# A change to a kernel

A Trainium2 kernel in Tile for eight cores. Each change is traced through the code before it is run; then its result is given, and at the end why.

## The inputs

From the reference program:

~~~python
D_MODEL = 2048
BATCH = 1
SEQ = 256
DEPTH = 1
N_BRANCH = 3
NORM_EPS = 1e-6
POOL_WINDOWS = (2, 4, 8, 16)
POOL_GROUPS = 4
POOL_WIDTH = D_MODEL // 2
POOL_GROUP_DIM = POOL_WIDTH // POOL_GROUPS
SSM_INNER = D_MODEL
SSM_HEAD_DIM = 64
SSM_HEADS = SSM_INNER // SSM_HEAD_DIM
SSM_GROUPS = 4
SSM_HEADS_PER_GROUP = SSM_HEADS // SSM_GROUPS
SSM_STATE = 128
SSM_CONV = 4
SSM_CONV_DIM = SSM_INNER + 2 * SSM_GROUPS * SSM_STATE
SSM_CHUNK = 128
SC_WIDTH = D_MODEL // 2
SC_KERNEL = 3
IN_SPLITS = (POOL_WIDTH, POOL_WIDTH, SSM_INNER, SSM_CONV_DIM, SSM_HEADS, SC_WIDTH, SC_WIDTH, SC_WIDTH, SC_WIDTH, N_BRANCH * D_MODEL)
IN_PROJ_DIM = 2 * POOL_WIDTH + SSM_INNER + SSM_CONV_DIM + SSM_HEADS + 4 * SC_WIDTH + N_BRANCH * D_MODEL
kernel_name = 'hybrid_pool_ssd_shortconv_gated_merge'
_first_inputs = setup_float32
_narrow_inputs = setup_float32
~~~

The reference program's inputs, by name, type and shape, before any split over the cores:

~~~text
x: bfloat16 [1, 256, 2048]
norm_w: bfloat16 [1, 2048]
w_in: bfloat16 [1, 2048, 17440]
b_gate: bfloat16 [1, 6144]
pool_w: bfloat16 [1, 4, 256, 256]
pool_scale: bfloat16 [1, 1024]
ssm_conv_w: bfloat16 [1, 4, 3072]
ssm_conv_b: bfloat16 [1, 3072]
ssm_dt_bias: bfloat16 [1, 32]
ssm_a_log: bfloat16 [1, 32]
ssm_d: bfloat16 [1, 32]
ssm_norm_w: bfloat16 [1, 2048]
sc_conv_w: bfloat16 [1, 3, 1024]
w_br_pool: bfloat16 [1, 1024, 2048]
w_br_ssm: bfloat16 [1, 2048, 2048]
w_br_conv: bfloat16 [1, 1024, 2048]
w_out: bfloat16 [1, 2048, 2048]
final_norm_w: bfloat16 [2048]
~~~

## The kernel

This version passes the check below.

~~~python
import numpy as np
import ml_dtypes
from concourse import mybir, bass
ALL = ("core_a", "core_b", "hbm")
BF = mybir.dt.bfloat16
F32 = mybir.dt.float32
OP = mybir.AluOpType
AF = mybir.ActivationFunctionType
GROUPS = [list(range(8))]
EPS = 1e-6
WBUFS = 11
XCOLS = ((0, 512), (512, 512), (1024, 512), (1536, 256), (1792, 256))
AHEAD = 3
O_PU, O_PG, O_Z, O_X, O_B, O_C, O_DT = 0, 1024, 2048, 4096, 6144, 6656, 7168
O_CB, O_CC, O_CV, O_CG, O_GL = 7200, 8224, 9248, 10272, 11296
def input_shard_spec():
    col = (None, None, ALL)
    return {
        "pool_w": (None, ("core_a", "core_b"), None, None),
        "pool_scale": (None, ALL),
        "ssm_dt_bias": (None, ALL),
        "ssm_a_log": (None, ALL),
        "ssm_d": (None, ALL),
        "ssm_norm_w": (None, ALL),
        "sc_conv_w": col,
        "w_br_pool": col,
        "w_br_ssm": col,
        "w_br_conv": col,
        "w_out": col,
        "final_norm_w": (ALL,),
    }
def _tables():
    bf = ml_dtypes.bfloat16
    s = np.arange(256)[:, None]
    t = np.arange(256)[None, :]
    pm = np.zeros((4, 256, 256), np.float32)
    inv = np.zeros((4, 256), np.float32)
    for g, win in enumerate((2, 4, 8, 16)):
        cnt = np.minimum(np.arange(256) + 1, win)
        pm[g] = ((t - s >= 0) & (t - s < win)) - np.where(s == t, cnt[None, :], 0)
        inv[g] = 1.0 / cnt
    pm = pm.reshape(4, 2, 128, 256).transpose(0, 2, 1, 3)
    i = np.arange(128)[:, None]
    j = np.arange(128)[None, :]
    eye = (i == j).astype(np.float32)
    le = (i <= j).astype(np.float32)
    gt = (i > j).astype(np.float32)
    tri = np.concatenate([le, gt], axis=1)
    return np.ascontiguousarray(pm).astype(bf), inv, tri.astype(bf), eye.astype(bf)
def kernel(tc, ins, outs):
    nc = tc.nc
    V, S, G, T = nc.vector, nc.scalar, nc.gpsimd, nc.tensor
    pm_np, inv_np, tri_np, eye_np = _tables()
    pm_d = nc.inline_tensor(pm_np, name="pool_windows")
    inv_d = nc.inline_tensor(inv_np, name="pool_counts")
    tri_d = nc.inline_tensor(tri_np, name="masks16")
    eye_d = nc.inline_tensor(eye_np, name="eye16")
    x = ins["x"][0].rearrange("(t p) d -> p t d", p=128)
    with (
        tc.sbuf_pool(name="sb", bufs=1) as P,
        tc.sbuf_pool(name="wp", bufs=WBUFS) as WP,
        tc.psum_pool(name="mm", bufs=4) as MM,
        tc.psum_pool(name="ps", bufs=4) as PS,
    ):
        ident = P.tile([128, 128], BF, name="ident")
        S.dma_start(out=ident[:], in_=eye_d[:, :])
        prm = P.tile([16, 128], BF, name="prm")
        S.dma_start(out=prm[0:16, :], in_=ins["norm_w"][0].rearrange("(k c) -> k c", c=128))
        warm = P.tile([128, 512], BF, name="warm")
        V.memset(warm[:], 0.0)
        xt = P.tile([128, 2, 2048], BF, name="xt")
        for c0, n in XCOLS:
            nc.sync.dma_start(out=xt[:, :, c0 : c0 + n], in_=x[:, :, c0 : c0 + n])
        pid = nc.sync.partition_id()
        hb = pid % 2
        pg_ = nc.gpsimd.partition_id()
        gg = pg_ // 2
        hv = nc.vector.partition_id() % 2
        ht = nc.tensor.partition_id() % 2
        nwn = P.tile([128, 2, 8], F32, name="nwn")
        V.memset(nwn[:, bass.ds(hv, 1), :], 0.0)
        one = P.tile([128, 1], F32, name="one")
        V.memset(one[:], 1.0)
        eps = P.tile([128, 2], F32, name="eps")
        V.memset(eps[:], EPS)
        S.activation(one[:], one[:], AF.Sqrt)
        def sb(shape, dt, name):
            return P.tile(shape, dt, name=name)
        bc_r = sb([128, 2, 256], BF, "bc_r")
        ex_r = sb([128, 6, 256], BF, "ex_r")
        ssq_r = sb([128, 2], F32, "ssq_r")
        all_p = sb([128, 8, 2, 256], BF, "all_p")
        all_s = sb([128, 8, 2, 256], BF, "all_s")
        all_m = [[sb([128, 8, 128], BF, "all_m%d%d" % (h, a)) for a in range(2)] for h in range(2)]
        fin_v = [sb([128, 8, 256], BF, "fin_v%d" % h) for h in range(2)]
        fin_s = [sb([128, 8, 2], F32, "fin_s%d" % h) for h in range(2)]
        cst = sb([128, 256], BF, "cst")
        tri_le, tri_gt = cst[:, 0:128], cst[:, 128:256]
        flight = []
        def load(out, in_, counted=True):
            ins = nc.sync.dma_start(out=out, in_=in_)
            if counted and len(flight) >= AHEAD:
                tc.add_manual_dep(
                    ins.ins, flight[-AHEAD].ins.name,
                    mybir.DependencyInfo(mybir.DependencyClass.Sync, mybir.DependencyReason.DATA),
                    reason="loads in flight",
                )
            if counted:
                flight.append(ins)
        def rows_in(half, off, n, width=256, cols=None, tile=None, o=None):
            w = WP.tile([128, 8, width], BF, name="w", tag="w") if tile is None else tile
            o = hb if o is None else o
            row = o * 1024 if half == 0 else (1 - o) * 1024
            src = ins["w_in"][0, bass.ds(row, 1024), bass.ds(off, n)].rearrange("(k p) c -> p k c", p=128)
            dst = w[:] if cols is None else w[:, :, cols]
            load(dst, src, n > 4)
            return w
        w_u = sb([128, 8, 260], BF, "w_u")
        wdt = sb([128, 8, 4], BF, "wdt")
        rows_in(0, (pid // 2) * 256 + O_PU, 256, cols=slice(0, 256), tile=w_u)
        rows_in(0, pid * 4 + O_DT, 4, cols=slice(256, 260), tile=w_u)
        rows_in(1, pid * 4 + O_DT, 4, tile=wdt)
        nc.sync.dma_start(out=cst[:], in_=tri_d[:, :])
        nhalf = sb([128, 2], F32, "nhalf")
        V.memset(nhalf[:], -0.5)
        ones_b = sb([128, 1], BF, "ones_b")
        V.memset(ones_b[:], 1.0)
        ones_w = sb([128, 128], BF, "ones_w")
        V.memset(ones_w[:], 1.0)
        xpad = sb([128, 4, 259], BF, "xpad")
        V.memset(xpad[:, :, 0:3], 0.0)
        cvp = sb([128, 258], BF, "cvp")
        V.memset(cvp[:, 0:2], 0.0)
        def mid_loads():
            hp = sb([128, 12], BF, "hp")
            for q, name in enumerate(("ssm_dt_bias", "ssm_a_log", "ssm_d")):
                G.dma_start(out=hp[:, 4 * q : 4 * q + 4], in_=ins[name][0].partition_broadcast(128))
            cw, cb = ins["ssm_conv_w"][0], ins["ssm_conv_b"][0]
            cpr = sb([5, 4, 128], BF, "cpr")
            for src, rows in ((cw, slice(0, 4)), (cb.unsqueeze(0), slice(4, 5))):
                G.dma_start(
                    out=cpr[rows, 0:2, :], in_=src[:, bass.ds(pg_ * 256, 256)].rearrange("j (k c) -> j k c", c=128)
                )
                G.dma_start(
                    out=cpr[rows, 2:4, :],
                    in_=src[:, 2048:3072].rearrange("j (s g c) -> j s g c", s=2, g=4)[:, :, bass.ds(gg, 1), :].rearrange(
                        "j s o c -> j s (o c)"
                    ),
                )
            return hp, cpr
        def late_loads():
            prm2 = sb([8, 2, 128], BF, "prm2")
            G.dma_start(
                out=prm2[0:3, :, :],
                in_=ins["b_gate"][0].rearrange("(b n) -> b n", b=3)[:, bass.ds(pg_ * 256, 256)].rearrange(
                    "b (k c) -> b k c", c=128
                ),
            )
            G.dma_start(out=prm2[3:4, :, :], in_=ins["ssm_norm_w"].rearrange("o (k c) -> o k c", c=128))
            G.dma_start(out=prm2[4:7, 0, :], in_=ins["sc_conv_w"][0])
            G.dma_start(out=prm2[7:8, 0, :], in_=ins["pool_scale"][:, :])
            pm = sb([128, 2, 256], BF, "pm")
            G.dma_start(out=pm[:], in_=pm_d[bass.ds(gg, 1)].rearrange("o p a t -> (o p) a t"))
            inv = sb([128, 256], F32, "inv")
            G.dma_start(out=inv[:], in_=inv_d[bass.ds(gg, 1)].rearrange("o t -> (o t)").partition_broadcast(128))
            return prm2, pm, inv
        shared = [bc_r, ex_r, ssq_r, all_p, all_s, *all_m[0], *all_m[1], *fin_v, *fin_s]
        with tc.manual_schedule(), tc.collective(replica_groups=GROUPS, shared_outs=[t[:] for t in shared], sems=15) as cc:
            _body(tc, cc, ins, outs, locals())
def _body(tc, cc, ins, outs, L):
    nc = tc.nc
    V, S, G, T = nc.vector, nc.scalar, nc.gpsimd, nc.tensor
    P, WP, MM, PS, sb, rows_in, load = (L[k] for k in ("P", "WP", "MM", "PS", "sb", "rows_in", "load"))
    pid, hb, hv, ht = (L[k] for k in ("pid", "hb", "hv", "ht"))
    xt, prm, nwn = L["xt"], L["prm"], L["nwn"]
    ident, tri_le, tri_gt = L["ident"][:], L["tri_le"], L["tri_gt"]
    ones_w, eps, warm = L["ones_w"], L["eps"], L["warm"]
    ones_b, nhalf, xpad, cvp, wdt, w_u = (L[k] for k in ("ones_b", "nhalf", "xpad", "cvp", "wdt", "w_u"))
    bc_r, ex_r, ssq_r, all_p, all_s = (L[k] for k in ("bc_r", "ex_r", "ssq_r", "all_p", "all_s"))
    all_m, fin_v, fin_s = L["all_m"], L["fin_v"], L["fin_s"]
    def pair_send(dst, src, sem):
        for arm in tc.SwitchCoreId([mybir.EngineType.Pool], n=128):
            cc.remote_dma(
                dst, src(int(arm) & 1), remote_sem=cc.sems[sem], pid=arm.pa.pnc ^ 1, routing_id=arm.pa.rid,
                dma_engine_mask=0xFFFF,
            )
        cc.wait_inc(cc.sems[sem], 16, acquire=[dst])
    free = list(range(3, 15))
    def cast(dst, src, pattern):
        sem = cc.sems[free.pop(0)]
        inc = cc.remote_dma_broadcast_einops(dst[:], src[:], remote_sem=sem, repeat=pattern)
        cc.wait_inc(sem, inc, acquire=[dst[:]])
    wps = PS.tile([128, 512], F32, name="wps", tag="ps")
    for i in range(9):
        T.matmul(wps[:], warm[:, 0:128], warm[:], start=True, stop=True)
        if i == 5:
            prm_ps = PS.tile([128, 16], BF, name="prm_ps", tag="ps")
            T.transpose(prm_ps[:], prm[0:16, :], ident[0:16, 0:16])
    xw = sb([128, 16, 256], BF, "xw")
    nwT = sb([128, 16], F32, "nwT")
    ssx = sb([128, 2, len(XCOLS)], F32, "ssx")
    junk = sb([128, 2, 512], BF, "junk")
    def squares(q):
        c0, n = XCOLS[q]
        sl = slice(c0, c0 + n)
        S.activation(junk[:, 0, 0:n], xt[:, 0, sl], AF.Square, accum_out=ssx[:, 0, q : q + 1])
        V.scalar_tensor_tensor(
            junk[:, 1, 0:n], xt[:, 1, sl], 1.0, xt[:, 1, sl], OP.mult, OP.mult, accum_out=ssx[:, 1, q : q + 1]
        )
    def flip(k0, k1):
        for k in range(k0, k1):
            pool, tag = (MM, "mm") if k % 8 < 4 else (PS, "ps")
            tp = pool.tile([128, 256], BF, name="tp", tag=tag)
            o = ht if k < 8 else 1 - ht
            for h in range(2):
                T.transpose(tp[:, 128 * h : 128 * h + 128], xt[:, h, bass.ds(o * 1024 + 128 * (k % 8), 128)], ident)
            if k % 2 == 0 or k in (7, 11):
                V.tensor_scalar(xw[:, k, :], tp[:], nwT[:, k : k + 1], None, OP.mult)
            else:
                S.activation(xw[:, k, :], tp[:], AF.Copy, scale=nwT[:, k : k + 1])
    for q in range(3):
        squares(q)
        if q == 0:
            V.tensor_copy(nwn[:].rearrange("p h k -> p (h k)"), prm_ps[:])
            for j in range(2):
                o = hv if j == 0 else 1 - hv
                V.tensor_copy(nwT[:, 8 * j : 8 * j + 8], nwn[:, bass.ds(o, 1), :].rearrange("p o k -> p (o k)"))
    hp, cpr = L["mid_loads"]()
    flip(0, 8)
    squares(3)
    squares(4)
    rx = sb([128, 2], F32, "rx")
    V.reduce_sum(rx[:], ssx[:], axis=mybir.AxisListType.X)
    S.activation(rx[:], rx[:], AF.Sqrt, scale=1.0 / 2048, bias=eps[:, 0:1])
    flip(8, 12)
    V.reciprocal(rx[:], rx[:])
    rxd = sb([128, 2, 128], BF, "rxd")
    for h in range(2):
        V.tensor_scalar(rxd[:, h, :], ident, rx[:, h : h + 1], None, OP.mult)
    flip(12, 16)
    u_tok = sb([128, 2, 256], BF, "u_tok")
    dtr = sb([128, 2, 4], F32, "dtr")
    ps_u, ps_dt = [], []
    def u_half(h):
        ps = MM.tile([128, 260], F32, name="ps_u", tag="mm")
        for k in range(8):
            T.matmul(ps[:], xw[:, k, 128 * h : 128 * h + 128], w_u[:, k, :], start=k == 0, stop=k == 7)
        ps_u.append(ps)
    def dt_half(h):
        ps = PS.tile([128, 4], F32, name="ps_dt", tag="ps")
        for k in range(8):
            T.matmul(ps[:], xw[:, 8 + k, 128 * h : 128 * h + 128], wdt[:, k, :], start=k == 0, stop=k == 7)
        ps_dt.append(ps)
    u_half(0)
    u_half(1)
    ps_rx = PS.tile([128, 256], F32, name="ps_rx", tag="ps")
    for h in range(2):
        T.matmul(ps_rx[:, 128 * h : 128 * h + 128], ones_w[:], rxd[:, h, :], start=True, stop=True)
    rB = sb([128, 256], BF, "rB")
    V.tensor_copy(rB[:], ps_rx[:])
    rB2 = rB[:].unsqueeze(1).to_broadcast([128, 2, 256])
    for h in range(2):
        dt_half(h)
        V.scalar_tensor_tensor(dtr[:, h, :], ps_u[h][:, 256:260], rx[:, h : h + 1], hp[:, 0:4], OP.mult, OP.add)
        V.scalar_tensor_tensor(dtr[:, h, :], ps_dt[h][:], rx[:, h : h + 1], dtr[:, h, :], OP.mult, OP.add)
    for h in range(2):
        S.activation(u_tok[:, h, :], ps_u[h][:, 0:256], AF.Copy, scale=rx[:, h : h + 1])
    hT = sb([128, 16, 256], BF, "hT")
    def proj(ws, act):
        ps = MM.tile([128, 2, 256], F32, name="ps_p", tag="mm")
        for a in range(2):
            for k in range(16):
                T.matmul(
                    ps[:, a, :], ws[k // 8][:, k % 8, 128 * a : 128 * a + 128], act[:, k, :],
                    start=k == 0, stop=k == 15,
                )
        return ps
    def proj_half(w, act, mid=None):
        ps = MM.tile([128, 2, 256], F32, name="ps_h", tag="mm")
        for a in range(2):
            for k in range(8):
                T.matmul(ps[:, a, :], w[:, k, 128 * a : 128 * a + 128], act[:, k, :], start=k == 0, stop=k == 7)
            if a == 0 and mid:
                mid()
        return ps
    w_bc = rows_in(0, (pid // 2) * 128 + O_B, 128, cols=slice(0, 128))
    rows_in(0, (pid // 2) * 128 + O_C, 128, cols=slice(128, 256), tile=w_bc)
    w_x = [rows_in(kh, pid * 256 + O_X, 256) for kh in range(2)]
    t_ab = sb([128, 2, 4], F32, "t_ab")
    V.scalar_tensor_tensor(t_ab[:], dtr[:], -1.0, dtr[:], OP.mult, OP.max)
    ea = sb([128, 4], F32, "ea")
    S.activation(ea[:], hp[:, 4:8], AF.Exp)
    S.activation(t_ab[:], t_ab[:], AF.Exp, scale=-1.0)
    S.activation(t_ab[:], t_ab[:], AF.Ln, bias=1.0)
    tiny = sb([128, 8], F32, "tiny")
    S.activation(tiny[:].rearrange("p (a b) -> p a b", a=2), t_ab[:], AF.Tanh)
    ps_bc = proj_half(w_bc, xw)
    bc_s = sb([128, 2, 256], BF, "bc_s")
    V.tensor_tensor(bc_s[:], ps_bc[:], rB2, OP.mult)
    pair_send(bc_r[:], lambda h: bc_s[:], 0)
    prm2, pm, inv = L["late_loads"]()
    for k in (0, 4):
        V.tensor_tensor(hT[:, k : k + 4, :], xw[:, k : k + 4, :], rB[:].unsqueeze(1).to_broadcast([128, 4, 256]), OP.mult)
    for k in range(8, 16, 2):
        G.tensor_tensor(hT[:, k : k + 2, :], xw[:, k : k + 2, :], rB2, OP.mult)
    dt = sb([128, 2, 4], F32, "dt")
    V.scalar_tensor_tensor(dt[:], dtr[:], 0.0, t_ab[:], OP.max, OP.add)
    la = sb([128, 2, 4], F32, "la")
    for h in range(2):
        V.scalar_tensor_tensor(la[:, h, :], dt[:, h, :], -1.0, ea[:], OP.mult, OP.mult)
    la_h = sb([128, 2, 4], BF, "la_h")
    V.tensor_copy(la_h[:], la[:])
    la_l = sb([128, 2, 4], BF, "la_l")
    V.tensor_tensor(la_l[:], la[:], la_h[:], OP.subtract)
    xbc = sb([128, 4, 256], BF, "xbc")
    def conv_silu(blocks):
        acc = {i: sb([128, 256], F32, "cacc%d" % i) for i in blocks}
        tap = lambda i, j: prmT[:, i, j : j + 1]
        for i in blocks:
            S.activation(acc[i][:], xpad[:, i, 3:259], AF.Identity, bias=tap(i, 4), scale=tap(i, 3))
        for j in (2, 1, 0):
            for i in blocks:
                V.scalar_tensor_tensor(acc[i][:], xpad[:, i, j : j + 256], tap(i, j), acc[i][:], OP.mult, OP.add)
        return acc
    def silu(acc):
        for i in acc:
            th = sb([128, 256], BF, "cth%d" % i)
            S.activation(th[:], acc[i][:], AF.Tanh)
            V.scalar_tensor_tensor(xbc[:, i, :], th[:], 1.0, acc[i][:], OP.add, OP.mult)
    bT, cT = xbc[:, 2, :], xbc[:, 3, :]
    cps = PS.tile([128, 4, 8], BF, name="prm_ps3", tag="ps")
    for i in range(4):
        T.transpose(cps[:, i, 0:5], cpr[:, i, :], ident[0:5, 0:5])
    prmT = sb([128, 4, 5], F32, "prmT")
    V.tensor_scalar(prmT[:], cps[:, :, 0:5], 0.5, None, OP.mult)
    dskf = sb([128, 2], F32, "dskf")
    for e in range(2):
        V.tensor_copy(
            dskf[64 * e : 64 * e + 64, :],
            hp[64 * e : 64 * e + 64, 8:12].rearrange("p (a e) -> p e a", e=2)[:, e, :],
        )
    lg = sb([128, 2, 2, 4, 128], BF, "lg")
    lab = sb([128, 2, 4, 64], BF, "lab")
    for c in range(2):
        for v, src in enumerate((la_h, la_l)):
            V.tensor_tensor(
                lg[:, c, v], tri_gt.unsqueeze(1).to_broadcast([128, 4, 128]),
                src[:, c, :].unsqueeze(2).to_broadcast([128, 4, 128]), OP.mult,
            )
    for v, src in enumerate((la_h, la_l)):
        V.tensor_copy(lab[:, v], src[:, 1, :].unsqueeze(2).to_broadcast([128, 4, 64]))
    ps_x = proj(w_x, xw)
    V.tensor_tensor(xpad[:, 2:4, 3:259], bc_s[:], bc_r[:], OP.add)
    acb = conv_silu((2, 3))
    V.tensor_tensor(xpad[:, 0:2, 3:259], ps_x[:], rB2, OP.mult)
    acx = conv_silu((0, 1))
    silu(acb)
    dec = sb([128, 2, 4, 128], BF, "dec")
    for c in range(2):
        ps = PS.tile([128, 4, 128], F32, name="ps_seg", tag="ps")
        for e in range(4):
            for v in range(2):
                T.matmul(ps[:, e, :], lg[:, c, v, e, :], tri_le, start=v == 0, stop=v == 1)
        S.activation(dec[:, c], ps[:], AF.Exp)
    ps = PS.tile([128, 4], F32, name="ps_end", tag="ps")
    T.matmul(ps[:], tri_gt, la_h[:, 0, :], start=True, stop=False)
    T.matmul(ps[:], tri_gt, la_l[:, 0, :], start=False, stop=True)
    toend = sb([128, 4], F32, "toend")
    S.activation(toend[:], ps[:], AF.Exp)
    fs = sb([128, 2, 128], F32, "fs")
    ps = PS.tile([128, 2, 128], F32, name="ps_fs", tag="ps")
    for a in range(2):
        for v in range(2):
            T.matmul(
                ps[:, a, :], lab[:, v, 2 * a : 2 * a + 2, :].rearrange("p e c -> p (e c)"), tri_le,
                start=v == 0, stop=v == 1,
            )
    S.activation(fs[:], ps[:], AF.Exp)
    silu(acx)
    w_z = [rows_in(kh, pid * 256 + O_Z, 256) for kh in range(2)]
    ps_z = proj(w_z, hT)
    zs = sb([128, 2, 256], BF, "zs")
    zth = sb([128, 2, 256], BF, "zth")
    S.activation(zth[:], ps_z[:], AF.Tanh, scale=0.5)
    ex_s = sb([128, 2, 6, 256], BF, "ex_s")
    def half_block(i, off, mid=None):
        ps = proj_half(rows_in(0, (pid // 2) * 256 + off, 256), hT, mid)
        S.copy(ex_s[:, :, i, :], ps[:])
    pw = sb([128, 2, 256], BF, "pw")
    load(pw[:], ins["pool_w"][0, 0].rearrange("(k p) d -> p k d", p=128))
    dps = PS.tile([128, 2, 256], F32, name="dps", tag="ps")
    for a in range(2):
        for h in range(2):
            T.matmul(dps[:, a, :], u_tok[:, h, 128 * a : 128 * a + 128], pm[:, h, :], start=h == 0, stop=h == 1)
    half_block(0, O_CC)
    ps = PS.tile([128, 128], BF, name="ps_bt", tag="ps")
    T.transpose(ps[:], bT[:, 0:128], ident)
    btok = sb([128, 128], BF, "btok")
    S.copy(btok[:], ps[:])
    cbm = sb([128, 2, 128], BF, "cbm")
    for c in range(2):
        ps = PS.tile([128, 128], F32, name="ps_cb", tag="ps")
        sl = slice(128 * c, 128 * c + 128)
        T.matmul(ps[:], bT[:, sl], cT[:, sl], start=True, stop=True)
        V.tensor_tensor(cbm[:, c, :], ps[:], tri_le, OP.mult)
    mt = sb([128, 2, 4, 128], BF, "mt")
    for c in range(2):
        V.tensor_tensor(mt[:, c], dec[:, c], cbm[:, c, :].unsqueeze(1).to_broadcast([128, 4, 128]), OP.mult)
    xdt = sb([128, 2, 256], BF, "xdt")
    for c in range(2):
        ps = PS.tile([128, 256], BF, name="ps_xt", tag="ps")
        for a in range(2):
            T.transpose(ps[:, 128 * a : 128 * a + 128], xbc[:, a, 128 * c : 128 * c + 128], ident)
        V.tensor_tensor(
            xdt[:, c, :].rearrange("p (e c) -> p e c", e=4),
            ps[:].rearrange("p (e c) -> p e c", e=4),
            dt[:, c, :].unsqueeze(2).to_broadcast([128, 4, 64]),
            OP.mult,
        )
    xde = sb([128, 256], BF, "xde")
    G.tensor_tensor(
        xde[:].rearrange("p (e c) -> p e c", e=4),
        xdt[:, 0, :].rearrange("p (e c) -> p e c", e=4),
        toend[:].unsqueeze(2).to_broadcast([128, 4, 64]),
        OP.mult,
    )
    dT = sb([128, 2, 256], BF, "dT")
    V.tensor_tensor(dT[:], dps[:], inv[:].unsqueeze(1).to_broadcast([128, 2, 256]), OP.mult)
    V.scalar_tensor_tensor(zs[:], zth[:], 1.0, ps_z[:], OP.add, OP.mult)
    half_block(1, O_CV)
    yps = PS.tile([128, 2, 256], F32, name="yps", tag="ps")
    for d in range(2):
        for a in range(2):
            T.matmul(yps[:, d, :], pw[:, a, 128 * d : 128 * d + 128], dT[:, a, :], start=a == 0, stop=a == 1)
    S.copy(ex_s[:, :, 5, :], yps[:])
    ps = PS.tile([128, 256], F32, name="ps_st", tag="ps")
    T.matmul(ps[:], btok[:], xde[:], start=True, stop=True)
    prev = sb([128, 256], BF, "prev")
    S.copy(prev[:], ps[:])
    yz = sb([128, 2, 256], F32, "yz")
    ysq = sb([128, 2, 256], BF, "ysq")
    for a in range(2):
        ps = PS.tile([128, 256], F32, name="ps_y", tag="ps")
        for e in range(2):
            for c in range(2):
                T.matmul(
                    ps[64 * e : 64 * e + 64, 128 * c : 128 * c + 128],
                    xdt[:, c, 128 * a + 64 * e : 128 * a + 64 * e + 64],
                    mt[:, c, 2 * a + e, :],
                    start=True, stop=True,
                )
        V.scalar_tensor_tensor(yz[:, a, :], xbc[:, a, :], dskf[:, a : a + 1], ps[:], OP.mult, OP.add)
    def finish_scan():
        ps_o = PS.tile([128, 2, 128], F32, name="ps_o", tag="ps")
        for a in range(2):
            T.matmul(ps_o[:, a, :], prev[:, 128 * a : 128 * a + 128], cT[:, 128:256], start=True, stop=True)
        yo = sb([128, 2, 128], F32, "yo")
        V.tensor_tensor(yo[:], ps_o[:], fs[:], OP.mult)
        for a in range(2):
            V.tensor_tensor(yz[:, a, 128:256], yz[:, a, 128:256], yo[:, a, :], OP.add)
            V.tensor_tensor(yz[:, a, :], yz[:, a, :], zs[:, a, :], OP.mult)
            S.activation(ysq[:, a, :], yz[:, a, :], AF.Square)
    half_block(2, O_CB, finish_scan)
    pp = PS.tile([128, 2, 8], BF, name="prm_ps2", tag="ps")
    T.transpose(pp[:, 0, :], prm2[:, 0, :], ident[0:8, 0:8])
    T.transpose(pp[:, 1, 0:4], prm2[0:4, 1, :], ident[0:4, 0:4])
    prmT2 = sb([128, 2, 8], F32, "prmT2")
    V.tensor_scalar(prmT2[:, 0, :], pp[:, 0, :], 0.5, None, OP.mult)
    V.tensor_scalar(prmT2[:, 1, 0:4], pp[:, 1, 0:4], 0.5, None, OP.mult)
    V.tensor_copy(prmT2[:, :, 3], pp[:, :, 3])
    par = lambda a, q: prmT2[:, a, q : q + 1]
    half_block(3, O_CG)
    ps_q = PS.tile([128, 2], F32, name="ps_ssq", tag="ps")
    for h in range(2):
        for a in range(2):
            T.matmul(ps_q[:, h : h + 1], ysq[:, a, 128 * h : 128 * h + 128], ones_b[:], start=a == 0, stop=a == 1)
    ssq = sb([128, 2], F32, "ssq")
    V.tensor_copy(ssq[:], ps_q[:])
    pair_send(ssq_r[:], lambda h: ssq[:], 1)
    half_block(4, O_PG)
    pair_send(ex_r[:], lambda h: ex_s[:, 1 - h], 2)
    rg = sb([128, 2], F32, "rg")
    V.tensor_tensor(rg[:], ssq[:], ssq_r[:], OP.add)
    V.tensor_scalar(rg[:], rg[:], 1.0 / 512, 4 * EPS, OP.mult, OP.add)
    G.tensor_tensor(rg[:], rg[:], nhalf[:], OP.pow)
    rgd = sb([128, 2, 128], BF, "rgd")
    for h in range(2):
        V.tensor_scalar(rgd[:, h, :], ident, rg[:, h : h + 1], None, OP.mult)
    gt = sb([128, 3, 2, 256], BF, "gt")
    def gate(b):
        ps = proj([rows_in(kh, pid * 256 + O_GL + 2048 * b, 256) for kh in range(2)], hT)
        for a in range(2):
            S.activation(gt[:, b, a, :], ps[:, a, :], AF.Tanh, bias=par(a, b), scale=0.5)
    gate(0)
    ps_r = PS.tile([128, 256], F32, name="ps_r", tag="ps")
    for h in range(2):
        T.matmul(ps_r[:, 128 * h : 128 * h + 128], ones_w[:], rgd[:, h, :], start=True, stop=True)
    ex = sb([128, 6, 256], BF, "ex")
    own = ex_s[:, bass.ds(hv, 1)].rearrange("p o s t -> p (o s) t")
    V.tensor_tensor(ex[:, 3:6, :], own[:, 3:6, :], ex_r[:, 3:6, :], OP.add)
    V.tensor_tensor(ex[:, 0:3, :], own[:, 0:3, :], ex_r[:, 0:3, :], OP.add)
    gth = sb([128, 2, 256], BF, "gth")
    S.activation(gth[:], ex[:, 3:5, :], AF.Tanh, scale=0.5)
    gsl = sb([128, 2, 256], BF, "gsl")
    mix_p = sb([128, 2, 256], BF, "mix_p")
    sacc = sb([128, 256], F32, "sacc")
    V.tensor_tensor(cvp[:, 2:258], ex[:, 0, :], ex[:, 1, :], OP.mult)
    V.scalar_tensor_tensor(gsl[:], gth[:], 1.0, ex[:, 3:5, :], OP.add, OP.mult)
    V.tensor_scalar(sacc[:], cvp[:, 2:258], par(0, 6), None, OP.mult)
    V.scalar_tensor_tensor(mix_p[:, 0, :], ex[:, 5, :], par(0, 7), gsl[:, 1, :], OP.mult, OP.mult)
    V.tensor_tensor(gsl[:, 0, :], gsl[:, 0, :], ex[:, 2, :], OP.mult)
    for j in (1, 0):
        V.scalar_tensor_tensor(sacc[:], cvp[:, j : j + 256], par(0, 4 + j), sacc[:], OP.mult, OP.add)
    V.tensor_tensor(mix_p[:, 1, :], sacc[:], gsl[:, 0, :], OP.mult)
    cast(all_p, mix_p, "R p a f -> S p R a f")
    mix_s = sb([128, 2, 256], BF, "mix_s")
    for a in range(2):
        V.scalar_tensor_tensor(mix_s[:, a, :], yz[:, a, :], par(a, 3), ps_r[:], OP.mult, OP.mult)
    cast(all_s, mix_s, "R p a f -> S p R a f")
    gate(2)
    gate(1)
    S.activation(eps[:, 1:2], eps[:, 0:1], AF.Sqrt)
    def load_rows(src, n):
        ws = []
        for i in range(n):
            w = WP.tile([128, 8, 256], BF, name="w", tag="w")
            load(w[:], src[1024 * i : 1024 * i + 1024, :].rearrange("(k p) c -> p k c", p=128))
            ws.append(w)
        return ws
    w_brp = load_rows(ins["w_br_pool"][0], 1)
    w_brc = load_rows(ins["w_br_conv"][0], 1)
    w_brs = load_rows(ins["w_br_ssm"][0], 2)
    xres = sb([128, 2, 256], BF, "xres")
    x = ins["x"][0].rearrange("(t p) d -> p t d", p=128)
    load(xres[:], x[:, :, bass.ds(pid * 256, 256)])
    fnw = sb([128, 256], BF, "fnw")
    load(fnw[:], ins["final_norm_w"][:].partition_broadcast(128))
    w_o = load_rows(ins["w_out"][0], 2)
    for h in range(2):
        hs = slice(128 * h, 128 * h + 128)
        mg = sb([128, 2, 128], F32, "mg%d" % h)
        for b, w, i in ((0, w_brp, 0), (2, w_brc, 1)):
            ps = MM.tile([128, 2, 128], F32, name="ps_b", tag="mm")
            for a in range(2):
                for k in range(8):
                    T.matmul(
                        ps[:, a, :], w[0][:, k, 128 * a : 128 * a + 128], all_p[:, k, i, hs], start=k == 0, stop=k == 7
                    )
            if b == 0:
                V.scalar_tensor_tensor(mg[:], gt[:, b, :, hs], 1.0, ps[:], OP.add, OP.mult)
            else:
                tmp = sb([128, 2, 128], F32, "mgt%d" % h)
                V.scalar_tensor_tensor(tmp[:], gt[:, b, :, hs], 1.0, ps[:], OP.add, OP.mult)
                V.tensor_tensor(mg[:], mg[:], tmp[:], OP.add)
        for a in range(2):
            ps = MM.tile([128, 128], F32, name="ps_s", tag="mm")
            for k in range(16):
                T.matmul(
                    ps[:], w_brs[k // 8][:, k % 8, 128 * a : 128 * a + 128], all_s[:, k // 2, k % 2, hs],
                    start=k == 0, stop=k == 15,
                )
            tmp = sb([128, 128], F32, "mgs%d%d" % (h, a))
            V.scalar_tensor_tensor(tmp[:], gt[:, 1, a, hs], 1.0, ps[:], OP.add, OP.mult)
            mgb = sb([128, 128], BF, "mgb%d%d" % (h, a))
            V.tensor_tensor(mgb[:], mg[:, a, :], tmp[:], OP.add)
            cast(all_m[h][a], mgb, "R p f -> S p R f")
    ov = outs[0][0].rearrange("(t p) (r c) -> p t r c", p=128, r=8)
    xn = [sb([128, 256], F32, "xn%d" % h) for h in range(2)]
    ss = [sb([128, 2], F32, "ss%d" % h) for h in range(2)]
    rf = [sb([128, 1], F32, "rf%d" % h) for h in range(2)]
    o = [sb([128, 8, 256], BF, "o%d" % h) for h in range(2)]
    def project(h, n):
        ns = slice(128 * n, 128 * n + 128)
        ps = MM.tile([128, 128], F32, name="ps_f", tag="mm")
        for k in range(16):
            w = 2 * (k % 8) + k // 8
            T.matmul(ps[:], all_m[h][k // 8][:, k % 8, :], w_o[w // 8][:, w % 8, ns], start=k == 0, stop=k == 15)
        V.scalar_tensor_tensor(xn[h][:, ns], ps[:], 0.5, xres[:, h, ns], OP.mult, OP.add)
        jk = sb([128, 128], BF, "jk%d%d" % (h, n))
        S.activation(jk[:], xn[h][:, ns], AF.Square, accum_out=ss[h][:, n : n + 1])
        v = sb([128, 128], BF, "v%d%d" % (h, n))
        V.tensor_tensor(v[:], xn[h][:, ns], fnw[:, ns], OP.mult)
        if n == 1:
            cast(fin_s[h], ss[h], "R p f -> S p R f")
        cast(fin_v[h][:, :, ns], v, "R p f -> S p R f")
    def rms(h):
        V.reduce_sum(rf[h][:], fin_s[h][:].rearrange("p r n -> p (r n)"), axis=mybir.AxisListType.X)
        S.activation(rf[h][:], rf[h][:], AF.Sqrt, scale=1.0 / 2048, bias=eps[:, 0:1])
        V.reciprocal(rf[h][:], rf[h][:])
    def store(h):
        for r0, r1, act in ((0, 3, False), (6, 8, True), (3, 6, False)):
            dst, src = o[h][:, r0:r1], fin_v[h][:, r0:r1]
            if act:
                S.activation(dst, src, AF.Copy, scale=rf[h][:])
            else:
                V.tensor_scalar(dst, src, rf[h][:], None, OP.mult)
            (S if act and h == 1 else nc.sync).dma_start(out=ov[:, h, r0:r1], in_=dst)
    project(0, 0)
    project(0, 1)
    project(1, 0)
    rms(0)
    project(1, 1)
    store(0)
    rms(1)
    store(1)
~~~

## The check

Each version is built for the chip and then run in the instruction-level simulator with its race detector on. The run must end, and the outputs must be finite and agree with the reference within bounds. A version can fail by a data race, a semaphore race, a deadlock, NaN or inf, wrong values, a read of memory that it has not written, or a refusal by the build. The simulator fills memory that was never written with NaN and refuses most reads of bytes that still belong to an earlier tile. Tile gives a tile its slot at its first write; tiles of one tag take their slots in the order in which the code first writes them, while other ready work may be reordered; a deadlock over slots is found when the kernel is built. The race detector takes semaphore waits and drains, with what follows from them, as order. Queue order serves between TensorE's matmuls and transposes, except in the row-tile case below; on another engine it does not order a compute instruction's write after an earlier compute instruction's read, whatever the distance. It also counts as data races, when nothing orders them, two engines on one PSUM bank and 32-partition quadrant, reads included; two matmuls from different row tiles of one tiling mode into one bank and quadrant; and two Pool instructions in which different Q7 cores both read or both write the same 16 partitions, the cores being counted from each operand's start partition. A wait on an engine's compute instruction covers its earlier compute instructions. Most reads of SBUF or PSUM bytes last written under another tensor's name are refused, padding included.

## Change 1, to the kernel above

~~~diff
--- before.py
+++ after.py
@@ -76,14 +76,15 @@
         pg_ = nc.gpsimd.partition_id()
         gg = pg_ // 2
         hv = nc.vector.partition_id() % 2
-        ht = nc.tensor.partition_id() % 2
-        nwn = P.tile([128, 2, 8], F32, name="nwn")
-        V.memset(nwn[:, bass.ds(hv, 1), :], 0.0)
+        ha = nc.scalar.partition_id() % 2
+        xw = [P.tile([128, 2, 256], BF, name="xw%d" % j) for j in range(8)]
+        V.memset(xw[0][:, bass.ds(hv, 1), 0:2], 0.0)
         one = P.tile([128, 1], F32, name="one")
         V.memset(one[:], 1.0)
         eps = P.tile([128, 2], F32, name="eps")
         V.memset(eps[:], EPS)
         S.activation(one[:], one[:], AF.Sqrt)
+        S.activation(xw[1][:, bass.ds(ha, 1), 0:1].rearrange("p o t -> p (o t)"), one[:], AF.Copy)
         def sb(shape, dt, name):
             return P.tile(shape, dt, name=name)
         bc_r = sb([128, 2, 256], BF, "bc_r")
@@ -171,8 +172,8 @@
     nc = tc.nc
     V, S, G, T = nc.vector, nc.scalar, nc.gpsimd, nc.tensor
     P, WP, MM, PS, sb, rows_in, load = (L[k] for k in ("P", "WP", "MM", "PS", "sb", "rows_in", "load"))
-    pid, hb, hv, ht = (L[k] for k in ("pid", "hb", "hv", "ht"))
-    xt, prm, nwn = L["xt"], L["prm"], L["nwn"]
+    pid, hb, hv, ha, xw = (L[k] for k in ("pid", "hb", "hv", "ha", "xw"))
+    xt, prm = L["xt"], L["prm"]
     ident, tri_le, tri_gt = L["ident"][:], L["tri_le"], L["tri_gt"]
     ones_w, eps, warm = L["ones_w"], L["eps"], L["warm"]
     ones_b, nhalf, xpad, cvp, wdt, w_u = (L[k] for k in ("ones_b", "nhalf", "xpad", "cvp", "wdt", "w_u"))
@@ -191,12 +192,12 @@
         inc = cc.remote_dma_broadcast_einops(dst[:], src[:], remote_sem=sem, repeat=pattern)
         cc.wait_inc(sem, inc, acquire=[dst[:]])
     wps = PS.tile([128, 512], F32, name="wps", tag="ps")
-    for i in range(9):
-        T.matmul(wps[:], warm[:, 0:128], warm[:], start=True, stop=True)
-        if i == 5:
-            prm_ps = PS.tile([128, 16], BF, name="prm_ps", tag="ps")
-            T.transpose(prm_ps[:], prm[0:16, :], ident[0:16, 0:16])
-    xw = sb([128, 16, 256], BF, "xw")
+    def heat(n):
+        for _ in range(n):
+            T.matmul(wps[:], warm[:, 0:128], warm[:], start=True, stop=True)
+    heat(7)
+    prm_ps = PS.tile([128, 16], BF, name="prm_ps", tag="ps")
+    T.transpose(prm_ps[:], prm[0:16, :], ident[0:16, 0:16])
     nwT = sb([128, 16], F32, "nwT")
     ssx = sb([128, 2, len(XCOLS)], F32, "ssx")
     junk = sb([128, 2, 512], BF, "junk")
@@ -207,49 +208,48 @@
         V.scalar_tensor_tensor(
             junk[:, 1, 0:n], xt[:, 1, sl], 1.0, xt[:, 1, sl], OP.mult, OP.mult, accum_out=ssx[:, 1, q : q + 1]
         )
-    def flip(k0, k1):
-        for k in range(k0, k1):
+    def flip(q):
+        c0, n = XCOLS[q]
+        for k in range(c0 // 128, (c0 + n) // 128):
             pool, tag = (MM, "mm") if k % 8 < 4 else (PS, "ps")
             tp = pool.tile([128, 256], BF, name="tp", tag=tag)
-            o = ht if k < 8 else 1 - ht
             for h in range(2):
-                T.transpose(tp[:, 128 * h : 128 * h + 128], xt[:, h, bass.ds(o * 1024 + 128 * (k % 8), 128)], ident)
-            if k % 2 == 0 or k in (7, 11):
-                V.tensor_scalar(xw[:, k, :], tp[:], nwT[:, k : k + 1], None, OP.mult)
+                T.transpose(tp[:, 128 * h : 128 * h + 128], xt[:, h, 128 * k : 128 * k + 128], ident)
+            on_v = k % 2 == 0 or k % 8 == 7
+            o = hv if on_v else ha
+            o = o if k < 8 else 1 - o
+            dst = xw[k % 8][:, bass.ds(o, 1), :].rearrange("p o t -> p (o t)")
+            if on_v:
+                V.tensor_scalar(dst, tp[:], nwT[:, k : k + 1], None, OP.mult)
             else:
-                S.activation(xw[:, k, :], tp[:], AF.Copy, scale=nwT[:, k : k + 1])
-    for q in range(3):
+                S.activation(dst, tp[:], AF.Copy, scale=nwT[:, k : k + 1])
+    V.tensor_copy(nwT[:], prm_ps[:])
+    for q in range(len(XCOLS)):
+        flip(q)
         squares(q)
-        if q == 0:
-            V.tensor_copy(nwn[:].rearrange("p h k -> p (h k)"), prm_ps[:])
-            for j in range(2):
-                o = hv if j == 0 else 1 - hv
-                V.tensor_copy(nwT[:, 8 * j : 8 * j + 8], nwn[:, bass.ds(o, 1), :].rearrange("p o k -> p (o k)"))
+        if q < 3:
+            heat(1)
     hp, cpr = L["mid_loads"]()
-    flip(0, 8)
-    squares(3)
-    squares(4)
     rx = sb([128, 2], F32, "rx")
     V.reduce_sum(rx[:], ssx[:], axis=mybir.AxisListType.X)
     S.activation(rx[:], rx[:], AF.Sqrt, scale=1.0 / 2048, bias=eps[:, 0:1])
-    flip(8, 12)
     V.reciprocal(rx[:], rx[:])
     rxd = sb([128, 2, 128], BF, "rxd")
     for h in range(2):
         V.tensor_scalar(rxd[:, h, :], ident, rx[:, h : h + 1], None, OP.mult)
-    flip(12, 16)
+    xin = lambda k, t=slice(0, 256): xw[k % 8][:, k // 8, t]
     u_tok = sb([128, 2, 256], BF, "u_tok")
     dtr = sb([128, 2, 4], F32, "dtr")
     ps_u, ps_dt = [], []
     def u_half(h):
         ps = MM.tile([128, 260], F32, name="ps_u", tag="mm")
         for k in range(8):
-            T.matmul(ps[:], xw[:, k, 128 * h : 128 * h + 128], w_u[:, k, :], start=k == 0, stop=k == 7)
+            T.matmul(ps[:], xin(k, slice(128 * h, 128 * h + 128)), w_u[:, k, :], start=k == 0, stop=k == 7)
         ps_u.append(ps)
     def dt_half(h):
         ps = PS.tile([128, 4], F32, name="ps_dt", tag="ps")
         for k in range(8):
-            T.matmul(ps[:], xw[:, 8 + k, 128 * h : 128 * h + 128], wdt[:, k, :], start=k == 0, stop=k == 7)
+            T.matmul(ps[:], xin(8 + k, slice(128 * h, 128 * h + 128)), wdt[:, k, :], start=k == 0, stop=k == 7)
         ps_dt.append(ps)
     u_half(0)
     u_half(1)
@@ -265,13 +265,16 @@
         V.scalar_tensor_tensor(dtr[:, h, :], ps_dt[h][:], rx[:, h : h + 1], dtr[:, h, :], OP.mult, OP.add)
     for h in range(2):
         S.activation(u_tok[:, h, :], ps_u[h][:, 0:256], AF.Copy, scale=rx[:, h : h + 1])
-    hT = sb([128, 16, 256], BF, "hT")
+    hT = [sb([128, 2, 256], BF, "hT%d" % j) for j in range(8)]
+    hin = lambda k: hT[k % 8][:, k // 8, :]
+    for j in (5, 6, 7):
+        G.tensor_tensor(hT[j][:], xw[j][:], rB2, OP.mult)
     def proj(ws, act):
         ps = MM.tile([128, 2, 256], F32, name="ps_p", tag="mm")
         for a in range(2):
             for k in range(16):
                 T.matmul(
-                    ps[:, a, :], ws[k // 8][:, k % 8, 128 * a : 128 * a + 128], act[:, k, :],
+                    ps[:, a, :], ws[k // 8][:, k % 8, 128 * a : 128 * a + 128], act(k),
                     start=k == 0, stop=k == 15,
                 )
         return ps
@@ -279,7 +282,7 @@
         ps = MM.tile([128, 2, 256], F32, name="ps_h", tag="mm")
         for a in range(2):
             for k in range(8):
-                T.matmul(ps[:, a, :], w[:, k, 128 * a : 128 * a + 128], act[:, k, :], start=k == 0, stop=k == 7)
+                T.matmul(ps[:, a, :], w[:, k, 128 * a : 128 * a + 128], act(k), start=k == 0, stop=k == 7)
             if a == 0 and mid:
                 mid()
         return ps
@@ -294,15 +297,11 @@
     S.activation(t_ab[:], t_ab[:], AF.Ln, bias=1.0)
     tiny = sb([128, 8], F32, "tiny")
     S.activation(tiny[:].rearrange("p (a b) -> p a b", a=2), t_ab[:], AF.Tanh)
-    ps_bc = proj_half(w_bc, xw)
+    ps_bc = proj_half(w_bc, xin)
     bc_s = sb([128, 2, 256], BF, "bc_s")
     V.tensor_tensor(bc_s[:], ps_bc[:], rB2, OP.mult)
     pair_send(bc_r[:], lambda h: bc_s[:], 0)
     prm2, pm, inv = L["late_loads"]()
-    for k in (0, 4):
-        V.tensor_tensor(hT[:, k : k + 4, :], xw[:, k : k + 4, :], rB[:].unsqueeze(1).to_broadcast([128, 4, 256]), OP.mult)
-    for k in range(8, 16, 2):
-        G.tensor_tensor(hT[:, k : k + 2, :], xw[:, k : k + 2, :], rB2, OP.mult)
     dt = sb([128, 2, 4], F32, "dt")
     V.scalar_tensor_tensor(dt[:], dtr[:], 0.0, t_ab[:], OP.max, OP.add)
     la = sb([128, 2, 4], F32, "la")
@@ -339,29 +338,35 @@
             dskf[64 * e : 64 * e + 64, :],
             hp[64 * e : 64 * e + 64, 8:12].rearrange("p (a e) -> p e a", e=2)[:, e, :],
         )
-    lg = sb([128, 2, 2, 4, 128], BF, "lg")
-    lab = sb([128, 2, 4, 64], BF, "lab")
-    for c in range(2):
-        for v, src in enumerate((la_h, la_l)):
-            V.tensor_tensor(
-                lg[:, c, v], tri_gt.unsqueeze(1).to_broadcast([128, 4, 128]),
-                src[:, c, :].unsqueeze(2).to_broadcast([128, 4, 128]), OP.mult,
-            )
-    for v, src in enumerate((la_h, la_l)):
-        V.tensor_copy(lab[:, v], src[:, 1, :].unsqueeze(2).to_broadcast([128, 4, 64]))
-    ps_x = proj(w_x, xw)
+    for j in range(5):
+        V.tensor_tensor(hT[j][:], xw[j][:], rB2, OP.mult)
+    ps_x = proj(w_x, xin)
     V.tensor_tensor(xpad[:, 2:4, 3:259], bc_s[:], bc_r[:], OP.add)
     acb = conv_silu((2, 3))
     V.tensor_tensor(xpad[:, 0:2, 3:259], ps_x[:], rB2, OP.mult)
     acx = conv_silu((0, 1))
     silu(acb)
     dec = sb([128, 2, 4, 128], BF, "dec")
+    seg = sb([128, 2, 4, 128], F32, "seg")
+    acs = sb([128, 2, 4], F32, "acs")
+    ps = PS.tile([128, 2, 4], F32, name="ps_ac", tag="ps")
+    for v, src in enumerate((la_h, la_l)):
+        T.matmul(ps[:].rearrange("p c e -> p (c e)"), tri_le, src[:].rearrange("p c e -> p (c e)"), start=v == 0, stop=v == 1)
+    V.tensor_copy(acs[:], ps[:])
     for c in range(2):
         ps = PS.tile([128, 4, 128], F32, name="ps_seg", tag="ps")
         for e in range(4):
-            for v in range(2):
-                T.matmul(ps[:, e, :], lg[:, c, v, e, :], tri_le, start=v == 0, stop=v == 1)
-        S.activation(dec[:, c], ps[:], AF.Exp)
+            for v, src in enumerate((la_h, la_l)):
+                T.matmul(
+                    ps[:, e, :], src[:, c, e : e + 1].to_broadcast([128, 128]), tri_le, start=v == 0, stop=v == 1
+                )
+        for e in range(4):
+            if e % 2:
+                S.activation(seg[:, c, e, :], ps[:, e, :], AF.Relu, scale=-1.0, bias=acs[:, c, e : e + 1])
+            else:
+                V.tensor_scalar(seg[:, c, e, :], ps[:, e, :], acs[:, c, e : e + 1], 0.0, OP.subtract, OP.min)
+                V.tensor_scalar(seg[:, c, e, :], seg[:, c, e, :], -1.0, None, OP.mult)
+        S.activation(dec[:, c], seg[:, c], AF.Exp, scale=-1.0)
     ps = PS.tile([128, 4], F32, name="ps_end", tag="ps")
     T.matmul(ps[:], tri_gt, la_h[:, 0, :], start=True, stop=False)
     T.matmul(ps[:], tri_gt, la_l[:, 0, :], start=False, stop=True)
@@ -370,21 +375,23 @@
     fs = sb([128, 2, 128], F32, "fs")
     ps = PS.tile([128, 2, 128], F32, name="ps_fs", tag="ps")
     for a in range(2):
-        for v in range(2):
+        for v, src in enumerate((la_h, la_l)):
             T.matmul(
-                ps[:, a, :], lab[:, v, 2 * a : 2 * a + 2, :].rearrange("p e c -> p (e c)"), tri_le,
+                ps[:, a, :], src[:, 1, 2 * a : 2 * a + 2].unsqueeze(2).to_broadcast([128, 2, 64]), tri_le,
                 start=v == 0, stop=v == 1,
             )
     S.activation(fs[:], ps[:], AF.Exp)
     silu(acx)
     w_z = [rows_in(kh, pid * 256 + O_Z, 256) for kh in range(2)]
-    ps_z = proj(w_z, hT)
+    ps_z = proj(w_z, xin)
     zs = sb([128, 2, 256], BF, "zs")
     zth = sb([128, 2, 256], BF, "zth")
-    S.activation(zth[:], ps_z[:], AF.Tanh, scale=0.5)
+    zr = sb([128, 2, 256], F32, "zr")
+    V.tensor_tensor(zr[:], ps_z[:], rB2, OP.mult)
+    S.activation(zth[:], zr[:], AF.Tanh, scale=0.5)
     ex_s = sb([128, 2, 6, 256], BF, "ex_s")
     def half_block(i, off, mid=None):
-        ps = proj_half(rows_in(0, (pid // 2) * 256 + off, 256), hT, mid)
+        ps = proj_half(rows_in(0, (pid // 2) * 256 + off, 256), hin, mid)
         S.copy(ex_s[:, :, i, :], ps[:])
     pw = sb([128, 2, 256], BF, "pw")
     load(pw[:], ins["pool_w"][0, 0].rearrange("(k p) d -> p k d", p=128))
@@ -426,7 +433,7 @@
     )
     dT = sb([128, 2, 256], BF, "dT")
     V.tensor_tensor(dT[:], dps[:], inv[:].unsqueeze(1).to_broadcast([128, 2, 256]), OP.mult)
-    V.scalar_tensor_tensor(zs[:], zth[:], 1.0, ps_z[:], OP.add, OP.mult)
+    V.scalar_tensor_tensor(zs[:], zth[:], 1.0, zr[:], OP.add, OP.mult)
     half_block(1, O_CV)
     yps = PS.tile([128, 2, 256], F32, name="yps", tag="ps")
     for d in range(2):
@@ -488,7 +495,7 @@
         V.tensor_scalar(rgd[:, h, :], ident, rg[:, h : h + 1], None, OP.mult)
     gt = sb([128, 3, 2, 256], BF, "gt")
     def gate(b):
-        ps = proj([rows_in(kh, pid * 256 + O_GL + 2048 * b, 256) for kh in range(2)], hT)
+        ps = proj([rows_in(kh, pid * 256 + O_GL + 2048 * b, 256) for kh in range(2)], hin)
         for a in range(2):
             S.activation(gt[:, b, a, :], ps[:, a, :], AF.Tanh, bias=par(a, b), scale=0.5)
     gate(0)
~~~

### Trace

1. Hunks in order.
   - Setup: `nwn` and `ht` go; `ha` (ScalarE register) and eight tiles `xw0..xw7` [128,2,256] bf16 come, with two small register-indexed writes.
   - Warm-up: seven matmuls into `wps`, then `prm_ps`; single `heat(1)` calls later. Tag `ps`.
   - `flip(q)`: static transposes of `xt`, register-indexed writes into `xw`; `nwT` copied whole.
   - `u_half`, `dt_half`, `proj`, `proj_half`: operands via `xin`/`hin`.
   - `hT`: eight tiles; 5..7 on Pool, 0..4 on VectorE.
   - Decay: `lg`, `lab` go; `ps_ac`, `acs`, `seg` come; stationary operands become broadcasts.
   - z: projected from `xw`, scaled into `zr`.

2. Does `xw` hold the same blocks? Formerly index k<8 held columns `ht*1024 + 128*k`, and k>=8 the other half. Now block k is global.
   - Core half 0: k=0 goes to `xw[0]` slot 0, k=9 to `xw[1]` slot 1.
   - Core half 1: k=0 goes to slot 1, k=9 to slot 1-1=0, k=15 to `xw[7]` slot 0.
   - `xin(k)` reads `xw[k % 8][:, k // 8]`, so k<8 gives slot 0, the core's own half, matching `rows_in(0, ...)` with row `hb*1024`.
   - `nwT[:, k]` is now global, and `prm_ps` column k is row k of `prm`, also global. The indices agree.

3. Are all bytes of `xw` written before they are read? The setup writes touch only 2 columns of `xw[0]` and 1 of `xw[1]`. `flip` writes 256 columns per k, and k and k+8 take complementary slots, so both slots of each tile are filled. The engine depends on k%8 alone (even or 7: VectorE; 1, 3, 5: ScalarE), so each tile has one main writer. The first write of `xw[1]` is on ScalarE and that of `xw[0]` on VectorE, matching. Tile tracks a tile's accesses and adds the semaphores. A slot start that is a register of value 0 or 1 cannot be narrowed to one slot at build, so static reads such as `xin(k)` wait for both writes. Every access is through the same tile names. Closed on that tracking.

4. Are the new register operands legal? `dst` is [128,1,256] rearranged to [128,256]; dim 0 remains the partition and the offset is 0 or 256 elements along it. ScalarE writes bf16 to SBUF. `S.activation(xw[1]..., one[:], AF.Copy)` reads `one` after its `Sqrt`, a same-engine dependency that Tile synchronises. `1 - ha` has the form that the passing code used as `1 - hv`. Nothing illegal appears.

5. Can `wps` starve tag `ps`, with four slots?
   - After `heat(7)`: `wps` 1, `prm_ps` 2. `flip(0)` uses MM for k=0..3.
   - `flip(1)`: tp4 and tp5 take slots 3 and 4; tp6 needs one. `wps` lives until the `heat(1)` after q=2, later in TensorE order.
   - Strict rotation would hand tp6 the slot of `wps` and deadlock. Slots come from a free pool, though, and `prm_ps` is released by `V.tensor_copy(nwT[:], prm_ps[:])`, ahead of every evacuation in VectorE order.
   - tp7 takes what tp4 or tp5 leaves; neither evacuation waits for a later transpose.
   - The unchanged code confirms the free pool: after `dps` come `ps_bt`, two `ps_cb` and two `ps_xt`, while `dps` is read by `dT` after the `xdt` operations. Rotation would cycle there.
   - After q=2 `wps` is free. In MM, k=8..11 follow the evacuations of k=0..3.
   No cycle.

6. Are warm-up matmuls a bank hazard? `wps` has its own slot, [128,512] fp32 being one bank, and only TensorE touches it. `squares` keeps its columns q of `ssx`, all five written before `reduce_sum`. Closed.

7. `hT`: `G.tensor_tensor(hT[j][:], xw[j][:], rB2, OP.mult)` for j=5,6,7 is SBUF only, and every operand starts at partition 0, so each Q7 core stays on its own partitions. It waits for `rB` and `xw`, neither of which waits for Pool. `mid_loads` precedes it; the sends follow. VectorE does j=0..4 before the `xpad` additions. All eight tiles, both slots, are filled before `half_block(0, O_CC)`, and `hin` indexes like `xin`.

8. Decay values. Old: sum of la over m<p<=t. New: `ps[m,t]` = A[t] = sum over p<=t, and `acs[m]` = A[m] through `tri_le` as stationary.
   - e even: min(A[t]-A[m],0), then times -1. e odd: Relu(-A[t]+A[m]). Both are max(A[m]-A[t],0), and la is negative.
   - `Exp` with scale -1 gives exp(A[t]-A[m]) for t>=m and 1 for t<m, as before; `cbm` masks t<m by `tri_le`.
   - Operands remain the split la_h+la_l and subtraction is in fp32. No exponent is positive, so no overflow. Values hold.

9. Matmul forms. `src[:, c, e : e + 1].to_broadcast([128, 128])` is a stationary operand of step 0. The Trainium skill's TensorE page puts the fast-weight-load column-step range at -1,023 to 1,024, which includes 0. The `fs` form is [128,2,64], 128 columns with steps 1 and 0; output column 64e+c gets la of head 2a+e, as `lab` gave. The skill's SBUF page describes operands as start address plus step/count pairs in a 4-D layout, so three dims encode. Whether the builder accepts 3-D weights is not shown; a small residual doubt. `ps_ac` moves 8 columns and its pair uses start on v=0 only.

10. Do VectorE and ScalarE collide on `ps_seg`? e=0,2 are read by VectorE and e=1,3 by ScalarE, in one bank and all quadrants. Two such reads are a conflict unless ordered. Tile serialises any same-bank pair of two engines within one tensor, disjoint columns included. The passing code exercises this on reads: `ps_u[h][:, 256:260]` by VectorE and `ps_u[h][:, 0:256]` by ScalarE, with no data path between `dtr` and `u_tok`. The chain V e0, S e1, V e2, S e3 follows queue order on both sides, so it cannot cycle. All eight matmuls precede the reads; each e closes its group before the next start clears the bank's bits, and finished data stays.

11. Decay scheduling. `acs` waits for `ps_ac`, which waits for `la_l`, computed earlier on VectorE. Tag `ps` then takes `ps_ac`, two `ps_seg`, `ps_end` and `ps_fs`; `ps_ac` is freed by `V.tensor_copy(acs[:], ps[:])`. The in-place `seg` multiply is a tracked VectorE dependency. `acs` is fp32, so pointer scalar and bias are sound. Closed.

12. z: scaling per token commutes with the contraction, so `zr` equals the old `ps_z`. `zth` uses `zr` at 0.5 and `zs` = (zth+1)*zr. `zr` is fp32 and written whole. MM is released earlier than before.

13. Space: gone are `lg` 4096, `lab` 1024 and `nwn` 64; added are `seg` 4096, `acs` 32 and `zr` 2048. Growth is about 1 KiB; a rough sum is about 194,000 of about 212,800 bytes. Fits.

14. Weighing: no fault followed to a failure. The riskiest new access is the split read of `ps_seg` by two engines, closed by Tile's same-bank ordering, which `ps_u` already needs. Next come the register-indexed writes of `xw` read statically, and the 3-D broadcast weights. The forecast is a pass, with a build refusal of those operands as the main remaining risk.

Verdict before the run: it passes the check (chance of passing: 83 in 100).

### Result

The version was refused by the build.

~~~text
AssertionError: matmul: the stationary operand (lhsT) lowers to [[8, 128], [1, 2], [0, 64]], which must be a [K, M] pattern with exactly one free dimension (got 3 dims including the partition dim); slice or rearrange lhsT so its free dims merge (the compiler back end: "RHS AP can only have one free dimension")
~~~

## Trying a fix

Step 9 left 3-D weights as a residual doubt; the build refuses them. In `[[8, 128], [1, 2], [0, 64]]`, 8 is the row of `la_h` or `la_l` ([128, 2, 4]) over 128 partitions; `[1, 2]` is the head slice `2 * a : 2 * a + 2`, and `[0, 64]` the repeat from `.unsqueeze(2).to_broadcast([128, 2, 64])`. Steps 1 and 0 do not merge into one free dimension, so the new `ps_fs` matmul has no legal stationary operand. The `ps_seg` operands repeat one head, hence have one free dimension. A repair has to supply weights with one free dimension and still put head `2 * a + e` on output partitions 64e to 64e+63. One matmul per head with 64 broadcast columns does that and keeps `lab` out; restoring `lab` would undo the change's direct reading.

~~~diff
--- before.py
+++ after.py
@@ -376,9 +376,11 @@
     ps = PS.tile([128, 2, 128], F32, name="ps_fs", tag="ps")
     for a in range(2):
-        for v, src in enumerate((la_h, la_l)):
-            T.matmul(
-                ps[:, a, :], src[:, 1, 2 * a : 2 * a + 2].unsqueeze(2).to_broadcast([128, 2, 64]), tri_le,
-                start=v == 0, stop=v == 1,
-            )
+        for e in range(2):
+            for v, src in enumerate((la_h, la_l)):
+                T.matmul(
+                    ps[64 * e : 64 * e + 64, a, :],
+                    src[:, 1, 2 * a + e : 2 * a + e + 1].to_broadcast([128, 64]), tri_le,
+                    start=v == 0, stop=v == 1,
+                )
     S.activation(fs[:], ps[:], AF.Exp)
     silu(acx)
~~~

Each `ps_fs` operand now has the single free pattern of step 0 and count 64, the form that `ps_seg` traced past this assertion. Eight matmuls replace four. Each two-matmul group closes before the next start, so cleared bits lose no sum; outputs at partitions 0 and 64 match the use in `ps_y`, with one row tile. No space is added. The remaining risk is a fault hidden behind the refusal, such as slots of tag `ps` beside the live `wps`. Chance of passing: 84 in 100.

The patched version passed the check.

The pass confirms that the builder accepts the one-head broadcast as weights, for `ps_seg` and for `ps_fs`, and that no slot deadlock or second fault was hidden; the patched version was not run on a chip. The patch cures the fault and adds no ordering. It gives up one 128-column matmul per `a` and term for two of 64 columns; `lab` stays out. The printed code shows no other stationary operand to mend.

## Why change 1 failed

The rule that decides the case is the builder's, given in the message: outside the DoubleRow modes, a stationary operand must be a [K, M] pattern whose free dimensions merge into one.

Before the change the packed copy `lab` protected this matmul. Its two-head slice lay contiguous, so `rearrange("p e c -> p (e c)")` made it one run of 128 columns. A view that repeats each head in place has no such run. The `ps_seg` operand repeats a single element and meets the rule.

On a chip. The build refuses this version, so no program exists and nothing reaches a chip.

The trace in hindsight. Step 9 failed. It reached the exact operand, "128 columns with steps 1 and 0", then inferred legality: "operands as start address plus step/count pairs in a 4-D layout, so three dims encode". That passage of the SBUF page describes the general encoding of an operand; the builder's rule for stationary weights is narrower, so an operand that encodes can still be refused. The step's "output column 64e+c" is a slip too: a column of the stationary operand becomes a partition of the output. The step left "a small residual doubt", and step 14 named a build refusal of those operands as the main remaining risk, yet the forecast was a pass at 83.

The printed code gave a warning. Every stationary operand of the passing kernel has one free dimension; even the slice of `lab`, a packed tile, was flattened by `rearrange("p e c -> p (e c)")` before use. The fast-weight-load range cited in the step speaks of one column step, which pointed the same way.

The patched version passed with every other line of the change in place. That bears out the forecasts of steps 5, 8 and 10 for the check: the slots of tag `ps`, the decay values and the split read of `ps_seg`.

To carry over. When a packed copy is replaced by a broadcast view as a matmul's stationary operand, write out its step/count list and merge what merges: outside the DoubleRow modes, more than one free dimension left, such as step 1 followed by step 0, is refused by the build.
